# A change to a kernel

A Trainium2 kernel in raw Bass. Each change is traced through the code before it is run; then its result is given, and at the end why.

## The inputs

From the reference program:

~~~python
D_MODEL = 1024
BATCH = 1
SEQ = 128
DEPTH = 2
DEC_BATCH = 1
DEC_SEQ = 128
PAST_LEN = 128
GRID_W = 64
GLA_HEADS = 4
GLA_DK = 64
GLA_DV = 128
GLA_KEY = GLA_HEADS * GLA_DK
GLA_VAL = GLA_HEADS * GLA_DV
GLA_GATE_RANK = 16
GLA_GATE_NORM = 16.0
GLA_CHUNK = 64
CONV_CH = 256
CONV_WIDTH = 31
NA_HEADS = 4
NA_HD = 64
NA_DIM = NA_HEADS * NA_HD
NA_WIN_ROWS = 8
NA_WIN_COLS = 16
NA_QBLOCK = 16
NA_KBLOCK = NA_QBLOCK + NA_WIN_COLS
MIX_WIDTH = GLA_VAL + CONV_CH + NA_DIM
IN_SPLITS = (GLA_KEY, GLA_KEY, GLA_VAL, GLA_VAL, 2 * GLA_GATE_RANK, 2 * CONV_CH, NA_DIM, NA_DIM, NA_DIM)
IN_WIDTH = 2 * GLA_KEY + 2 * GLA_VAL + 2 * GLA_GATE_RANK + 2 * CONV_CH + 3 * NA_DIM
N_EXPERTS = 64
TOP_K = 8
N_GROUPS = 8
TOPK_GROUPS = 4
EXPERT_DIM = 256
SHARED_DIM = 256
ROUTED_SCALE = 2.5
MOE_BLOCK = 128
EPS = 1e-6
kernel_name = 'hybrid_gla_conv_natten_moe_diffusion_step'
~~~

The reference program's inputs, by name, type and shape:

~~~text
x_prompt: float32 [1, 128, 1024]
x_sample: float32 [1, 128, 1024]
state_gla: float32 [1, 2, 2, 4, 64, 128]
cache_na_k: float32 [1, 2, 4, 128, 64]
cache_na_v: float32 [1, 2, 4, 128, 64]
c: float32 [1, 1024]
c_ctx: float32 [1024]
w_ada: float32 [2, 1024, 6144]
b_ada: float32 [2, 6144]
norm_mix: float32 [2, 1024]
norm_ffn: float32 [2, 1024]
w_in: float32 [2, 1024, 2848]
gla_w_gate: float32 [2, 2, 16, 256]
gla_b_gate: float32 [2, 2, 256]
gla_out_norm: float32 [2, 128]
conv_dw: float32 [2, 31, 256]
conv_dw_b: float32 [2, 256]
conv_ln_g: float32 [2, 256]
conv_ln_b: float32 [2, 256]
conv_pw: float32 [2, 256, 256]
na_q_norm: float32 [2, 64]
na_k_norm: float32 [2, 64]
na_rpb: float32 [2, 4, 15, 31]
w_out: float32 [2, 1024, 1024]
router_w: float32 [2, 1024, 64]
router_bias: float32 [2, 64]
exp_w_gate: float32 [2, 64, 1024, 256]
exp_w_up: float32 [2, 64, 1024, 256]
exp_w_down: float32 [2, 64, 256, 1024]
sh_w_gate: float32 [2, 1024, 256]
sh_w_up: float32 [2, 1024, 256]
sh_w_down: float32 [2, 256, 1024]
~~~

## The kernel

This version passes the check below. Parts that the changes do not touch are left out, as marked.

~~~python
import concourse.bass as bass
from concourse import mybir
F32 = mybir.dt.float32
BF16 = mybir.dt.bfloat16
ALU = mybir.AluOpType
ACT = mybir.ActivationFunctionType
AX = mybir.AxisListType
P = 128
D = 1024
KT = D // P
DEPTH = 2
STREAMS = 2
# ... lines 13 to 26 left out
EXPERTS = 64
# ... lines 28 to 31 left out
FF = 256
ROUTED_SCALE = 2.5
# ... lines 34 to 36 left out
SLOTS = 4
SLOT = 3 * KT * FF
# ... lines 39 to 42 left out
PRE_SLOTS = 3
C_ADA = len(IN_CHUNKS)
C_OUT = C_ADA + ADA_CHUNKS
C_SH = C_OUT + OUT_CHUNKS
PRE = C_SH + 1
# ... lines 48 to 52 left out
UNITS_IN += [(2, 0, 512, False, st) for st in range(STREAMS)]
UNITS_IN += [(3, c0, w, False, st) for st in range(STREAMS) for c0, w in ((0, 512), (512, 256))]
UNITS_IN += [(4, 0, 512, False, st) for st in range(STREAMS)]
# ... lines 56 to 81 stand in the diff
    row = flat[layer, first:first + 1]
    ap = [list(d) for d in row.ap]
    return bass.AP(row.tensor, row.offset, [[1, GRID_W], [RPB_COLS, 2], [1, GRID_W]])
def expert_slot(e):
    return (e + 2) % SLOTS
def build(nc, A):
    def sb(name, shape, dt=F32):
        return nc.alloc_sbuf_tensor(name, shape, dt)
    s = {name: nc.alloc_semaphore(name) for name in SIGNALS}
    ring = sb("ring", [P, SLOTS, SLOT])
# ... lines 92 to 106 left out
    sm = sb("sm", [P, 256])
    ident = sb("ident", [P, P])
# ... lines 109 to 124 left out
    gk = sb("gk", [P, DK])
    wpw = sb("wpw", [P, 2, CONV_CH])
# ... lines 127 to 137 stand in the diff
            self.base, self.at = base, 0
        def take(self, n):
            self.at += n
# ... lines 141 to 161 left out
    X = hT[:, :, :].rearrange("p k n -> p (k n)").rearrange("p (b l n) -> p b l n", b=2, n=P)
# ... lines 163 to 165 left out
    cSq = tm[:, 4:8, :].rearrange("p (s a) n -> p s (a n)", s=2)
    g2 = cat[:, :, :].rearrange("p k n -> p (k n)").rearrange("p (s n) -> p s n", s=2)
# ... lines 168 to 184 stand in the diff
    biased = naf[:, 128:256].rearrange("p (s n) -> p s n", s=2)
    chosen = naf[:, 256:384].rearrange("p (s n) -> p s n", s=2)
    top = naf[:, 384:512].rearrange("p (s g n) -> p s g n", s=2, n=8)
# ... lines 188 to 197 stand in the diff
    order = naf[0:EXPERTS, 1284:1348]
    order_i = naf[0:EXPERTS, 1348:1412].bitcast(mybir.dt.int32)
    load_rank = naf[0:EXPERTS, 1412:1413]
    sel = naf[:, 964:1092].rearrange("p (s e) -> p s e", s=2)
    rank, best = (naf[:, at:at + 16].rearrange("p (s n) -> p s n", s=2) for at in (656, 672))
    tot = naf[:, 688:690]
    ps = nc.alloc_psum_tensor("ps", [P, 8, 512], F32)
    def bank(b, lo=0, hi=512):
        return ps[:, b, lo:hi]
# ... lines 207 to 215 left out
    def number(view, pattern, base=0, mult=0):
        step(nc.gpsimd.iota(view, pattern, base=base, channel_multiplier=mult,
                            allow_small_or_imprecise_dtypes=True))
# ... lines 219 to 223 left out
        for kt in range(KT):
# ... lines 225 to 232 left out
    def load_bias(eng, which, lo, hi, sem):
        for c in range(4):
            eng.dma_start(ada[32 * c + 2:32 * c + 3, lo:hi, :],
                          A["b_ada"][bass.ds(which, 1), :].rearrange("l (n c m) -> l n c m", c=4, m=P)[:, lo:hi, c, :])\
# ... lines 237 to 250 stand in the diff
            keep(flip[:], ALU.not_equal, 1.0, -(P - 1), [[1, P]], 1)
            for c in range(4):
# ... lines 253 to 309 left out
    def pre_slot(n):
        return n % PRE_SLOTS
    def pre_loaded(eng, n):
        eng.wait_ge(chunk_in[pre_slot(n)], 16 * (n // PRE_SLOTS + 1))
    def load_gate_up(eng, slot, weights, sem):
        for j, w in enumerate(weights):
            dma_in(eng, slot[:, KT * FF * j:KT * FF * (j + 1)].rearrange("p (k n) -> p k n", k=KT),
                   w.rearrange("(p k) n -> p k n", k=KT), sem)
    def load_down(eng, slot, w, sem):
        dma_in(eng, slot[:, 2 * KT * FF:SLOT].rearrange("p (j n) -> p j n", j=2),
               w.rearrange("(p j) n -> p j n", j=2), sem)
    def gate_up(slot, k):
        return slot[:, 0:2 * KT * FF].rearrange("p (a k n) -> p a k n", a=2, k=KT)[:, :, k, :]
    def down(slot, j, half):
        return slot[:, 2 * KT * FF:SLOT].rearrange("p (j n) -> p j n", j=2)[:, j, 512 * half:512 * (half + 1)]
    def chunk_used(eng, n):
        if n < C_ADA:
            eng.wait_ge(s["proj_done"], LAST_UNIT[n] + 1)
        elif n < C_OUT:
            eng.wait_ge(s["ada_done"], n - C_ADA + 1)
        elif n < C_SH:
            eng.wait_ge(s["mix_shown"], 2 * (n - C_OUT + 1))
# ... lines 332 to 338 stand in the diff
    following = (layer + 1) % DEPTH
    with nc.Block() as block:
        @block.sync
        def _(sp):
            dma_in(sp, gbc[:], A["norm_mix"][bass.ds(layer, 1), :].partition_broadcast(P)[:, 0, :], s["norm_in"])
            for n in range(PRE):
                if n >= PRE_SLOTS:
                    chunk_used(sp, n - PRE_SLOTS)
                slot = ring[:, pre_slot(n), :]
                sem = chunk_in[pre_slot(n)]
# ... lines 349 to 352 left out
                elif n < C_ADA:
                    c0, cw = IN_CHUNKS[n]
                    dma_in(sp, slot[:, 0:KT * cw].rearrange("p (k n) -> p k n", k=KT),
                           A["w_in"][layer, :, c0:c0 + cw].rearrange("(p k) n -> p k n", k=KT), sem)
# ... lines 357 to 388 left out
                if n == PRE_SLOTS:
                    for half in range(2):
                        for hh in range(HEADS):
                            sp.dma_start(
                                biasr[64 * half:64 * (half + 1), hh, :].rearrange("p (r k) -> p r k", k=GRID_W),
                                rpb_window(A["na_rpb"], layer, hh, half)).then_inc(s["attn_in"], 16)
                    for a, name in enumerate(("cache_na_k", "cache_na_v")):
# ... lines 396 to 429 stand in the diff
            link(nc.vector.tensor_tensor(t, r0, r0, ALU.mult))
            link(nc.vector.tensor_tensor(t, t, v, ALU.mult))
            link(nc.vector.tensor_scalar(t, t, -0.5, 1.5, ALU.mult, ALU.add))
            link(nc.vector.tensor_tensor(r, r0, t, ALU.mult))
        def rsqrt_act(act, link, k, v, r0):
            act.wait_ge(s["var_ready"], k + 1)
            link(nc.scalar.activation(r0, v, ACT.Ln))
            nc.scalar.activation(r0, r0, ACT.Exp, scale=-0.5).then_inc(s["root_ready"], 1)
        def numbers(k, part):
            at, n = ((0, 2), (20, 16), (10, 2), (100, 4), (120, 4), (140, 2))[k]
# ... lines 440 to 463 left out
        def _(pe):
            mm = nc.tensor.matmul
# ... lines 466 to 712 left out
            for st in range(STREAMS):
                for kt in range(KT):
                    last = mm(bank(4 + st), hT[:, kt, P * st:P * (st + 1)], gate_up(shared, kt),
                              start=(kt == 0), stop=(kt == KT - 1))
                last.then_inc(s["sh_gu"], 1)
# ... lines 718 to 726 stand in the diff
                    pe.wait_ge(s["tables_kept"], 1)
                    for a in range(4):
                        last = mm(bank(7, EXPERTS * a, EXPERTS * (a + 1)), tables[:, a, :], order, start=True, stop=True)
                    last.then_inc(s["sorted_shown"], 1)
            pe.wait_ge(s["places"], 1)
            for b in range(4):
                mm(bank(b), zero[:], mf[:, 0:4, :].rearrange("p l n -> p (l n)"), start=True, stop=False,
                   skip_group_check=True)
            def gather(X_bank, onehot, half):
                for k in range(KT // 2):
                    for st in range(STREAMS):
                        for part in range(3):
                            last = mm(bank(X_bank, P * k, P * (k + 1)), hs[:, part, st, KT // 2 * half + k, :],
# ... lines 740 to 771 stand in the diff
            gather(6, G[0], 0).then_inc(s["X_shown"], 1)
            for st in range(STREAMS):
                pe.wait_ge(s["sh_act"], st + 1)
                a_in = acts[:, st, :].rearrange("t (p j) -> t j p", j=2)
# ... lines 776 to 778 left out
            pe.wait_ge(s["X_kept"], 1)
            gather(6, G[0], 1).then_inc(s["X_shown"], 1)
            for st in range(STREAMS):
                pe.wait_ge(s["sh_kept"], st + 1)
                for half in range(2):
                    for j in range(2):
# ... lines 785 to 855 stand in the diff
            def link(ins):
                count[0] += 1
                ins.then_inc(s["act_step"], 1)
                act.wait_ge(s["act_step"], count[0])
            def two(b):
                return ps[:, b:b + 2, :].rearrange("p b n -> p (b n)")
            def squares(k):
# ... lines 863 to 867 left out
                last.then_inc(s["square_done"], 1)
# ... lines 869 to 995 left out
            for st in range(STREAMS):
                if st == 1:
                    act.wait_ge(s["tables_shown"], 1)
                    nc.scalar.copy(tables, ps[0:EXPERTS, 6, :].rearrange("p (a n) -> p a n", a=4))\
                      .then_inc(s["tables_kept"], 1)
                act.wait_ge(s["sh_gu"], st + 1)
                nc.scalar.activation(silu[:, st, :], bank(4 + st, 0, FF), ACT.Silu).then_inc(s["sh_silu"], 1)
            def keep_X(b, half):
                return nc.scalar.copy(X_e[:, b, KT // 2 * half:KT // 2 * (half + 1), :],
                                      bank(6).rearrange("p (k n) -> p k n", n=P))
            act.wait_ge(s["X_shown"], 1)
            keep_X(0, 0).then_inc(s["X_kept"], 1)
            for st in range(STREAMS):
                act.wait_ge(s["sh_turned"], st + 1)
                nc.scalar.copy(sh_actT[:, st, :], bank(4 + st, 0, FF)).then_inc(s["sh_kept"], 1)
            act.wait_ge(s["X_shown"], 2)
# ... lines 1012 to 1055 stand in the diff
            def link(ins):
                count[0] += 1
                ins.then_inc(s["dve_step"], 1)
                dve.wait_ge(s["dve_step"], count[0])
            tt, ts, stt = nc.vector.tensor_tensor, nc.vector.tensor_scalar, nc.vector.scalar_tensor_tensor
# ... lines 1061 to 1063 left out
            def modulate(k, norm):
                dve.wait_ge(s["square_done"], k + 1)
                rsqrt_dve(dve, link, norm, *[numbers(norm, j) for j in range(5)], 1.0 / D)
                dve.wait_ge(s["norm_in"], 16 * (k + 1))
                for st in range(STREAMS):
# ... lines 1069 to 1072 left out
                    tt(h[:, st, :], h[:, st, :], two(4 * st + 2), ALU.add).then_inc(s["h_ready"], 1)
# ... lines 1074 to 1184 left out
                    nc.vector.tensor_copy(t, bank((4, 5, 0, 1)[u])).then_inc(s["dve_step"], 1)
# ... lines 1186 to 1215 left out
            for st in range(STREAMS):
                last = nc.vector.match_replace(out=chosen[:, st, :], in_to_replace=best[:, st, :],
# ... lines 1218 to 1229 stand in the diff
                link(stt(out=place[:, st, 0:EXPERTS], in0=bank(2, 64 * st, 64 * (st + 1)), scalar=1.0,
                         in1=sel[:, st, :], op0=ALU.add, op1=ALU.mult))
                link(ts(place[:, st, 0:EXPERTS], place[:, st, 0:EXPERTS], -1.0, None, ALU.add))
            link(nc.vector.tensor_copy(own_load, ps[0:EXPERTS, 2, 192:192 + EXPERTS]))
# ... lines 1234 to 1325 stand in the diff
        @block.gpsimd
        def _(pool):
# ... lines 1328 to 1423 left out
~~~

## The check

Each version is built for the chip and then run in the instruction-level simulator with its race detector on. The run must end, and the outputs must be finite and agree with the reference within bounds. A version can fail by a data race, a semaphore race, a deadlock, NaN or inf, wrong values, a read of memory that it has not written, or a refusal by the build. The simulator fills memory that was never written with NaN and refuses most reads of bytes that still belong to an earlier tile. The race detector takes semaphore waits and drains, with what follows from them, as order. Queue order serves between TensorE's matmuls and transposes, except in the row-tile case below; on another engine it does not order a compute instruction's write after an earlier compute instruction's read, whatever the distance. It also counts as data races, when nothing orders them, two engines on one PSUM bank and 32-partition quadrant, reads included; two matmuls from different row tiles of one tiling mode into one bank and quadrant; and two Pool instructions in which different Q7 cores both read or both write the same 16 partitions, the cores being counted from each operand's start partition. A wait on an engine's compute instruction covers its earlier compute instructions. Most reads of SBUF or PSUM bytes last written under another tensor's name are refused, padding included.

## Change 1, to the kernel above

~~~diff
--- before.py
+++ after.py
@@ -56,26 +56,41 @@
 LAST_UNIT = [max(u for u, unit in enumerate(UNITS_IN) if unit[0] == c) for c in range(len(IN_CHUNKS))]
 PROJ_BANKS = (2, 3, 6, 7)
 STORES = 4
-CAP = (64, 64)
-FIRST = (0, CAP[0])
-TILES = ((0, 64, 0), (64, 64, 1))
-SKEW = CAP[0] // CAP[1]
-PASSES = STREAMS * P // CAP[1]
-EPAIRS = EXPERTS // 2
-TURN = SLOTS // 2
+TILE = 32
+WIDTHS = [(4,), (1, 1, 1, 1), (2, 2), (3, 1), (2, 2), (1, 1, 1, 1), (3, 1), (2, 2), (2, 2), (1, 1, 1, 1),
+          (3, 1), (2, 2), (2, 2), (1, 1, 1, 1), (3, 1), (2, 2), (2, 2), (3, 1), (1, 1, 1, 1), (2, 2), (3, 1),
+          (2, 1, 1), (2, 2), (3, 1), (2, 2), (1, 1, 1, 1)]
+PASSES = len(WIDTHS)
+WIDE = [sum(ws.count(w) for ws in WIDTHS) for w in range(5)]
+def placed():
+    at = {w: sum(WIDE[w + 1:]) for w in range(1, 5)}
+    experts = []
+    for ws in WIDTHS:
+        first = 0
+        experts.append([])
+        for w in ws:
+            experts[-1].append((at[w], first, w))
+            at[w] += 1
+            first += w
+    return experts
+PLACED = placed()
+LOADED = [(p, r) for p, experts in enumerate(PLACED) for r, first, w in experts]
+EXPERT_PASS = [p for p, r in LOADED]
+assert sorted(r for p, r in LOADED) == list(range(EXPERTS)) and all(sum(ws) == P // TILE for ws in WIDTHS)
+LEFT_ROUNDS = 2
 R_DW, R_DWB, R_LNG, R_LNB, R_ON, R_QN, R_KN, R_END = 0, 31, 32, 33, 34, 35, 36, 37
 SIGNALS = """x_loaded c_loaded const_set const_step matrices c_sig c_step first_in0 first_in1
 first_in2 first_in3 first_done first_kept first_bias bias_next small_in vec_in norm_in attn_in shared_in chunk_in0 chunk_in1 chunk_in2
-expert_in0 expert_in1 expert_in2 expert_in3 act_step dve_step ada_done ada_kept bias_in square_done var_ready
+gate_in0 gate_in1 gate_in2 gate_in3 down_in0 down_in1 down_in2 down_in3 act_step dve_step ada_done ada_kept bias_in square_done var_ready
 root_ready mod_shown h_ready hT_shown hT_ready vec_shown vec_ready proj_done proj_kept z_shown la_log la_ready
 conv_sig tap conv_ready convT_shown ctok_ready convB_shown conv_neg cact_ready pw_shown cat_conv nq_ready
 kco_ready nT_shown nT_ready bias_ready scores_shown max_ready p_exp p_ready pT_shown pT_ready pv_shown cat_na
 gg_sig decay_shown E_ready X_ready pair_shown masked att_ready o_shown go_ready goT_shown cat_gla st_pre
 st_exp kd_ready st_shown st_kept mix_shown x_mid logits_shown scored g2_shown g2_kept stored y_out hs1 hs2 hs3 ordered tables_shown
-tables_kept sorted_shown order_ready over_want
+tables_kept sorted_shown order_ready
 rest1 rest2 chosen_ready counted places sh_gu sh_silu sh_act sh_turned sh_kept sh_done G_ready
-S_ready X_shown X_kept gu_done gu_free silu_done act_done turned turn_kept Y_shown Y_kept scattered over_G over_GS over_Xs
-over_Xk over_gu over_silu over_act over_turned over_kept over_Ys over_Yk over_done over_left""".split()
+S_ready X_shown X_kept gu_done silu_done act_done turned turn_kept Y_shown Y_kept scattered left_in left_hot left_G left_Xs
+left_Xk left_gu left_silu left_act left_turned left_kept left_Ys left_Yk left_done""".split()
 def rpb_window(rpb, layer, head, half):
     flat = rpb.rearrange("l h r c -> l (h r c)")
     first = head * RPB_HEAD + (WIN_ROWS - 2 + half) * RPB_COLS + (WIN_COLS - 1) - (GRID_W - 1)
@@ -127,11 +142,10 @@
     wr = sb("wr", [P, KT, EXPERTS])
     rbias = sb("rbias", [P, EXPERTS])
     hpad = sb("hpad", [P, 2, STREAMS, P + 2 * HALO])
-    gate = sb("gate", [P, STREAMS, EXPERTS + 4])
+    gate = sb("gate", [P, STREAMS, EXPERTS])
     ones = sb("ones", [P, P])
-    wanted = sb("wanted", [P, 2, P])
-    want = sb("want", [P, P])
-    rank_at = sb("rank_at", [P, EXPERTS])
+    wanted = sb("wanted", [P, LEFT_ROUNDS * P])
+    caps = sb("caps", [P, EXPERTS])
     expert_no = sb("expert_no", [P, EXPERTS])
     class Scratch:
         def __init__(self, base):
@@ -168,17 +182,15 @@
     silu = qT[:, :, :]
     acts = kT[:, :, :]
     turn = v[:, 0, :]
-    turn_over = v[:, 1, :]
     sh_actT = v[:, :, 0:FF]
     hs = mid[:, 2048:5120].bitcast(BF16).rearrange("p (c s k n) -> p c s k n", c=3, s=STREAMS, k=KT)
     X_e = h[:, :, :].rearrange("p s (k n) -> p s k n", k=KT)
     hTf = hT[:, :, :].rearrange("p k n -> p (k n)")
-    Y, Y_over = hTf[:, 0:D], hTf[:, D:2 * D]
+    Y = hTf[:, 0:D]
     tmf = tm[:].rearrange("p l n -> p (l n)")
     G = [tmf[:, 128 * b:128 * (b + 1)].bitcast(BF16).rearrange("p (s n) -> p s n", s=STREAMS)
-         for b in range(3)]
-    S = [tmf[:, 384 + 256 * b:384 + 256 * (b + 1)].rearrange("p (s n) -> p s n", s=STREAMS)
          for b in range(2)]
+    S = tmf[:, 384:640].rearrange("p (s n) -> p s n", s=STREAMS)
     tables = tmf[0:EXPERTS, 0:4 * P].rearrange("p (a n) -> p a n", a=4)
     naf = nax[:].rearrange("p s n -> p (s n)")
     scores = naf[:, 0:128].rearrange("p (s n) -> p s n", s=2)
@@ -188,10 +200,11 @@
     ties = naf[:, 1092:1220].rearrange("p (s g n) -> p s g n", s=2, n=8)
     beats = naf[:, 1220:1348].rearrange("p (s g n) -> p s g n", s=2, n=8)
     grp = naf[:, 640:656].rearrange("p (s g) -> p s g", s=2)
-    place = naf[:, 700:836].rearrange("p (s e) -> p s e", s=2)
+    place = naf[:, 700:828].rearrange("p (s e) -> p s e", s=2)
     load = naf[0:EXPERTS, 836:900]
-    most = naf[0:EXPERTS, 900:932]
-    most_i = naf[0:EXPERTS, 932:964].bitcast(mybir.dt.int32)
+    left_i = naf[0:EXPERTS, 900:964].bitcast(mybir.dt.int32)
+    any_left = naf[0:EXPERTS, 692:693]
+    any_left_i = naf[0:EXPERTS, 693:694].bitcast(mybir.dt.int32)
     own_load = naf[0:EXPERTS, 1092:1156]
     own_key = naf[0:EXPERTS, 1156:1220]
     keys = naf[0:EXPERTS, 1220:1284]
@@ -237,14 +250,13 @@
                .then_inc(sem, 16)
     CONSTANTS = ((cs, 0.0), (ident, 0.0), (flip, 0.0), (pick, 0.0), (mf, 1.0), (mb, 1.0), (suf, 1.0), (maskf, 1.0),
                  (maskb, 1.0), (maskr, 0.0), (tri8, 1.0), (zero, 0.0), (s0, 0.0), (wg, 0.0), (lrT, 1.0), (hpad, 0.0),
-                 (gate, 0.0), (ones, 1.0), (wanted[:, 1, 0:CAP[0]], float(CAP[0])), (wanted[:, 1, CAP[0]:], float(CAP[1])))
+                 (ones, 1.0)) + tuple(
+                     (caps[:, sum(WIDE[w + 1:]):sum(WIDE[w:])], float(TILE * w)) for w in range(1, 5))
     first_in = [s["first_in0"], s["first_in1"], s["first_in2"], s["first_in3"]]
     with nc.Block() as block:
         @block.gpsimd
         def _(pool):
-            for first, cap in zip(FIRST, CAP):
-                number(wanted[:, 0, first:first + cap], [[1, cap]])
-            number(rank_at[:], [[1, EXPERTS]])
+            number(wanted[:], [[1, LEFT_ROUNDS * P]])
             number(expert_no[:], [[0, EXPERTS]], mult=1)
             pool.wait_ge(s["const_set"], len(CONSTANTS))
             keep(ident[:], ALU.not_equal, 1.0, 0, [[-1, P]], 1)
@@ -332,7 +344,8 @@
         else:
             eng.wait_ge(s["sh_done"], STREAMS)
     chunk_in = [s["chunk_in0"], s["chunk_in1"], s["chunk_in2"]]
-    expert_in = [s["expert_in0"], s["expert_in1"], s["expert_in2"], s["expert_in3"]]
+    gate_in = [s["gate_in0"], s["gate_in1"], s["gate_in2"], s["gate_in3"]]
+    down_in = [s["down_in0"], s["down_in1"], s["down_in2"], s["down_in3"]]
     N_SMALL, N_VEC, N_ATTN = 18, 8, 2 * HEADS + 2
     layers = nc.Fori(0, DEPTH)
     layer = layers.__enter__()
@@ -396,34 +409,31 @@
                         dma_in(sp, kvc[:, a, :].rearrange("p (h d) -> p h d", h=HEADS),
                                A[name][0, layer].rearrange("h t d -> t h d"), s["attn_in"])
             sp.wait_ge(s["order_ready"], 1)
-            firsts = [sp.value_load(order_i[0:1, k:k + 1], min_val=0, max_val=EXPERTS - 1) for k in range(SLOTS)]
-            for k in range(SLOTS):
+            def gate_up_free(k):
                 slot = expert_slot(k)
-                if slot < PRE_SLOTS:
-                    last = max(n for n in range(PRE) if pre_slot(n) == slot)
-                    chunk_used(sp, last)
+                if k >= SLOTS:
+                    sp.wait_ge(s["gu_done"], EXPERT_PASS[k - SLOTS] + 1)
+                elif slot < PRE_SLOTS:
+                    chunk_used(sp, max(n for n in range(PRE) if pre_slot(n) == slot))
                 else:
                     sp.wait_ge(s["st_kept"], 1)
                     sp.wait_ge(s["go_ready"], STREAMS)
                     sp.wait_ge(s["stored"], 16 * STORES * (layer + 1))
-                e = firsts[k]
-                load_gate_up(sp, ring[:, slot, :],
-                             [A[w][layer, bass.ds(e, 1)][0] for w in ("exp_w_gate", "exp_w_up")], expert_in[slot])
-                load_down(sp, ring[:, slot, :], A["exp_w_down"][layer, bass.ds(e, 1)][0], expert_in[slot])
-            with sp.Fori(1, EXPERTS // SLOTS) as i:
-                for pair in range(TURN):
-                    e = [sp.value_load(order_i[0:1, bass.ds(i * SLOTS + q, 1)], min_val=0, max_val=EXPERTS - 1)
-                         for q in (2 * pair, 2 * pair + 1)]
-                    sp.wait_ge(s["gu_free"], i * TURN + pair - TURN + 1)
-                    for q in (2 * pair, 2 * pair + 1):
-                        load_gate_up(sp, ring[:, expert_slot(q), :],
-                                     [A[w][layer, bass.ds(e[q % 2], 1)][0] for w in ("exp_w_gate", "exp_w_up")],
-                                     expert_in[expert_slot(q)])
-                    sp.wait_ge(s["Y_shown"], i * (2 * TURN) + 2 * (pair - 1))
-                    sp.wait_ge(s["over_done"], i * (TURN * (PASSES - 1)) + (PASSES - 1) * (pair - 1))
-                    for q in (2 * pair, 2 * pair + 1):
-                        load_down(sp, ring[:, expert_slot(q), :],
-                                  A["exp_w_down"][layer, bass.ds(e[q % 2], 1)][0], expert_in[expert_slot(q)])
+            for p in range(PASSES):
+                wave = [k for k in range(EXPERTS) if EXPERT_PASS[k] == p]
+                e = {}
+                for k in wave:
+                    r = LOADED[k][1]
+                    e[k] = sp.value_load(order_i[0:1, r:r + 1], min_val=0, max_val=EXPERTS - 1)
+                    gate_up_free(k)
+                    load_gate_up(sp, ring[:, expert_slot(k), :],
+                                 [A[w][layer, bass.ds(e[k], 1)][0] for w in ("exp_w_gate", "exp_w_up")],
+                                 gate_in[expert_slot(k)])
+                for k in wave:
+                    if k >= SLOTS:
+                        sp.wait_ge(s["Y_shown"], 2 * EXPERT_PASS[k - SLOTS] + 2)
+                    load_down(sp, ring[:, expert_slot(k), :], A["exp_w_down"][layer, bass.ds(e[k], 1)][0],
+                              down_in[expert_slot(k)])
         def rsqrt_dve(dve, link, k, ss, v, r0, t, r, scale):
             nc.vector.tensor_scalar(v, ss, scale, EPS, ALU.mult, ALU.add).then_inc(s["var_ready"], 1)
             dve.wait_ge(s["root_ready"], k + 1)
@@ -718,9 +728,9 @@
                 if st == 0:
                     pe.wait_ge(s["ordered"], 1)
                     for st2 in range(STREAMS):
-                        nc.tensor.transpose(ps[0:EXPERTS, 6, P * st2:P * (st2 + 1)], place[:, st2, 0:EXPERTS], ident[:])
+                        nc.tensor.transpose(ps[0:EXPERTS, 6, P * st2:P * (st2 + 1)], place[:, st2, :], ident[:])
                         last = nc.tensor.transpose(ps[0:EXPERTS, 6, P * (2 + st2):P * (3 + st2)],
-                                                   gate[:, st2, 0:EXPERTS], ident[:])
+                                                   gate[:, st2, :], ident[:])
                     last.then_inc(s["tables_shown"], 1)
                     mm(ps[0:EXPERTS, 7, 256:256 + EXPERTS], expert_no[0:EXPERTS, :], order, start=True, stop=True)
                     mm(ps[0:EXPERTS, 7, 320:320 + EXPERTS], own_load, order, start=True, stop=True)
@@ -740,32 +750,36 @@
                                       onehot[:, st],
                                       start=(st == 0 and part == 0), stop=(st == STREAMS - 1 and part == 2))
                 return last
-            def gate_up_pair(b, slots):
+            def tiles(p):
+                k0 = EXPERT_PASS.index(p)
+                return [(TILE * (first + i), expert_slot(k0 + c))
+                        for c, (r, first, w) in enumerate(PLACED[p]) for i in range(w)]
+            def gate_up_pass(b, tiles):
                 for kt in range(KT):
-                    for first, n, c in TILES:
-                        last = mm(ps[first:first + n, 4, :], X_e[:, b, kt, first:first + n],
-                                  gate_up(ring[:, slots[c], :], kt), start=(kt == 0), stop=(kt == KT - 1))
+                    for first, slot in tiles:
+                        last = mm(ps[first:first + TILE, 4, :], X_e[:, b, kt, first:first + TILE],
+                                  gate_up(ring[:, slot, :], kt), start=(kt == 0), stop=(kt == KT - 1))
                 return last
-            def turn_pair(weights):
+            def turn_weights():
                 for st in range(STREAMS):
                     nc.tensor.transpose(bank(5, FF + P * st, FF + P * (st + 1)),
-                                        weights[:, st], ident[:])
-            def turn_acts(b):
-                a_in = acts[:, b, :].rearrange("t (p j) -> t j p", j=2)
+                                        S[:, st], ident[:])
+            def turn_acts():
+                a_in = acts[:, 0, :].rearrange("t (p j) -> t j p", j=2)
                 for j in range(2):
                     last = nc.tensor.transpose(bank(5, P * j, P * (j + 1)), a_in[:, j, :], ident[:])
                 return last
-            def down_pair(turned, slots, half):
+            def down_pass(tiles, half):
                 for j in range(2):
-                    for first, n, c in TILES:
-                        last = mm(ps[first:first + n, 7, :], turned[:, P * j + first:P * j + first + n],
-                                  down(ring[:, slots[c], :], j, half), start=(j == 0), stop=(j == 1))
+                    for first, slot in tiles:
+                        last = mm(ps[first:first + TILE, 7, :], turn[:, P * j + first:P * j + first + TILE],
+                                  down(ring[:, slot, :], j, half), start=(j == 0), stop=(j == 1))
                 return last
-            def scatter(turned, y):
+            def scatter():
                 for st in range(STREAMS):
                     for half in range(2):
-                        last = mm(bank(2 * st + half), turned[:, FF + P * st:FF + P * (st + 1)],
-                                  y[:, 512 * half:512 * (half + 1)], start=False, stop=False, skip_group_check=True)
+                        last = mm(bank(2 * st + half), turn[:, FF + P * st:FF + P * (st + 1)],
+                                  Y[:, 512 * half:512 * (half + 1)], start=False, stop=False, skip_group_check=True)
                 return last
             pe.wait_ge(s["G_ready"], 1)
             pe.wait_ge(s["hs3"], STREAMS)
@@ -785,71 +799,65 @@
                         last = mm(bank(2 * st + half), sh_actT[:, st, P * j:P * (j + 1)], down(shared, j, half),
                                   start=False, stop=False, skip_group_check=True)
                 last.then_inc(s["sh_done"], 1)
-            with pe.Fori(0, EPAIRS // TURN) as i:
-                for q in range(TURN):
-                    slots = (expert_slot(2 * q), expert_slot(2 * q + 1))
-                    tokens = pe.value_load(most_i[0:1, bass.ds(i * TURN + q, 1)], min_val=0, max_val=SKEW * STREAMS * P)
-                    for c in range(2):
-                        pe.wait_ge(expert_in[slots[c]], i * 48 + 48)
-                    pe.wait_ge(s["X_kept"], i * (2 * TURN) + 2 * q + 2)
-                    gate_up_pair(q, slots).then_inc(s["gu_done"], 1)
-                    pe.wait_ge(s["Y_kept"], i * (2 * TURN) + 2 * q + 2)
-                    scatter(turn, Y).then_inc(s["scattered"], 1)
-                    pe.wait_ge(s["S_ready"], i * TURN + q + 1)
-                    turn_pair(S[0])
-                    pe.wait_ge(s["act_done"], i * TURN + q + 1)
-                    turn_acts(0).then_inc(s["turned"], 1)
-                    with pe.If(tokens < CAP[0] + 1):
-                        pe.wait_ge(s["gu_done"], i * TURN + q + 1)
-                        pe.sem_inc(s["gu_free"], 1)
-                    pe.wait_ge(s["G_ready"], i * TURN + q + 2)
+            for p in range(PASSES):
+                q = p % 2
+                used = [EXPERT_PASS.index(p) + c for c in range(len(PLACED[p]))]
+                for k in used:
+                    pe.wait_ge(gate_in[expert_slot(k)], 32 * (k // SLOTS + 1))
+                pe.wait_ge(s["X_kept"], 2 * p + 2)
+                gate_up_pass(q, tiles(p)).then_inc(s["gu_done"], 1)
+                if p:
+                    pe.wait_ge(s["Y_kept"], 2 * p)
+                    scatter().then_inc(s["scattered"], 1)
+                pe.wait_ge(s["S_ready"], p + 1)
+                turn_weights()
+                pe.wait_ge(s["act_done"], p + 1)
+                turn_acts().then_inc(s["turned"], 1)
+                if p + 1 < PASSES:
+                    pe.wait_ge(s["G_ready"], p + 2)
                     gather(6, G[1 - q], 0).then_inc(s["X_shown"], 1)
-                    pe.wait_ge(s["turn_kept"], i * TURN + q + 1)
-                    down_pair(turn, slots, 0).then_inc(s["Y_shown"], 1)
-                    pe.wait_ge(s["X_kept"], i * (2 * TURN) + 2 * q + 3)
+                for k in used:
+                    pe.wait_ge(down_in[expert_slot(k)], 16 * (k // SLOTS + 1))
+                pe.wait_ge(s["turn_kept"], p + 1)
+                down_pass(tiles(p), 0).then_inc(s["Y_shown"], 1)
+                if p + 1 < PASSES:
+                    pe.wait_ge(s["X_kept"], 2 * p + 3)
                     gather(6, G[1 - q], 1).then_inc(s["X_shown"], 1)
-                    pe.wait_ge(s["Y_kept"], i * (2 * TURN) + 2 * q + 3)
-                    down_pair(turn, slots, 1).then_inc(s["Y_shown"], 1)
-                    def further(r):
-                        m = (i * TURN + q) * (PASSES - 1) + r
-                        pe.wait_ge(s["X_kept"], i * (2 * TURN) + 2 * q + 4)
-                        pe.wait_ge(s["Y_kept"], i * (2 * TURN) + 2 * q + 4)
-                        pe.wait_ge(s["over_GS"], m)
-                        gather(6, G[2], 0).then_inc(s["over_Xs"], 1)
-                        pe.wait_ge(s["over_Xk"], m * 2 - 1)
-                        gather(6, G[2], 1).then_inc(s["over_Xs"], 1)
-                        turn_pair(S[1])
-                        pe.wait_ge(s["over_Xk"], m * 2)
-                        gate_up_pair(q, slots).then_inc(s["over_gu"], 1)
-                        pe.wait_ge(s["over_act"], m)
-                        turn_acts(1).then_inc(s["over_turned"], 1)
-                        pe.wait_ge(s["over_kept"], m)
-                        down_pair(turn_over, slots, 0).then_inc(s["over_Ys"], 1)
-                        pe.wait_ge(s["over_Yk"], m * 2 - 1)
-                        down_pair(turn_over, slots, 1).then_inc(s["over_Ys"], 1)
-                        pe.wait_ge(s["over_Yk"], m * 2)
-                        scatter(turn_over, Y_over).then_inc(s["over_done"], 1)
-                        pe.wait_ge(s["over_done"], m)
-                        pe.sem_inc(s["over_left"], 1)
-                    def skipped(k):
-                        for name, n in (("over_Xs", 2), ("over_gu", 1), ("over_turned", 1), ("over_Ys", 2),
-                                        ("over_done", 1)):
-                            pe.sem_inc(s[name], n * k)
-                    with pe.If(tokens > CAP[0]):
-                        further(1)
-                        with pe.If(tokens > 2 * CAP[0]):
-                            with pe.Fori(2, PASSES) as r:
-                                with pe.If(tokens > r * CAP[0]):
-                                    further(r)
-                                with pe.Else():
-                                    skipped(1)
+                pe.wait_ge(s["Y_kept"], 2 * p + 1)
+                down_pass(tiles(p), 1).then_inc(s["Y_shown"], 1)
+            pe.wait_ge(s["Y_kept"], 2 * PASSES)
+            scatter().then_inc(s["scattered"], 1)
+            left_any = pe.value_load(any_left_i[0:1, 0:1], min_val=0, max_val=STREAMS * P)
+            with pe.If(left_any > 0):
+                pe.wait_ge(s["scattered"], PASSES)
+                pe.sem_inc(s["left_done"], 1)
+                left_tiles = [(TILE * i, 0) for i in range(P // TILE)]
+                with pe.Fori(0, EXPERTS) as k:
+                    tokens = pe.value_load(left_i[0:1, bass.ds(k, 1)], min_val=0, max_val=STREAMS * P)
+                    for r in range(LEFT_ROUNDS):
+                        m = k * LEFT_ROUNDS + r + 1
+                        with pe.If(tokens > P * r):
+                            pe.wait_ge(s["left_G"], m)
+                            gather(6, G[0], 0).then_inc(s["left_Xs"], 1)
+                            turn_weights()
+                            pe.wait_ge(s["left_Xk"], m * 2 - 1)
+                            gather(6, G[0], 1).then_inc(s["left_Xs"], 1)
+                            pe.wait_ge(s["left_Xk"], m * 2)
+                            pe.wait_ge(s["left_in"], k * 48 + 48)
+                            gate_up_pass(0, left_tiles).then_inc(s["left_gu"], 1)
+                            pe.wait_ge(s["left_act"], m)
+                            turn_acts().then_inc(s["left_turned"], 1)
+                            pe.wait_ge(s["left_kept"], m)
+                            down_pass(left_tiles, 0).then_inc(s["left_Ys"], 1)
+                            pe.wait_ge(s["left_Yk"], m * 2 - 1)
+                            down_pass(left_tiles, 1).then_inc(s["left_Ys"], 1)
+                            pe.wait_ge(s["left_Yk"], m * 2)
+                            scatter().then_inc(s["left_done"], 1)
+                            pe.wait_ge(s["left_done"], m + 1)
                         with pe.Else():
-                            skipped(PASSES - 2)
-                        pe.sem_inc(s["gu_free"], 1)
-                    with pe.Else():
-                        skipped(PASSES - 1)
-            pe.wait_ge(s["Y_kept"], 2 * EPAIRS + 2)
-            scatter(turn, Y).then_inc(s["scattered"], 1)
+                            for name, n in (("left_Xs", 2), ("left_gu", 1), ("left_turned", 1), ("left_Ys", 2),
+                                            ("left_done", 1)):
+                                pe.sem_inc(s[name], n)
         @block.scalar
         def _(act):
             count = [0]
@@ -1012,44 +1020,42 @@
             keep_X(0, 1).then_inc(s["X_kept"], 1)
             act.wait_ge(s["sh_done"], STREAMS)
             act.wait_ge(s["places"], 1)
-            with act.Fori(0, EPAIRS // TURN) as i:
-                for q in range(TURN):
-                    act.wait_ge(s["gu_done"], i * TURN + q + 1)
-                    act.wait_ge(s["sh_act"], STREAMS)
-                    nc.scalar.activation(silu[:, 0, :], bank(4, 0, FF), ACT.Silu).then_inc(s["silu_done"], 1)
-                    act.wait_ge(s["turned"], i * TURN + q + 1)
-                    nc.scalar.copy(turn, bank(5)).then_inc(s["turn_kept"], 1)
+            for p in range(PASSES):
+                act.wait_ge(s["gu_done"], p + 1)
+                act.wait_ge(s["sh_act"], STREAMS)
+                nc.scalar.activation(silu[:, 0, :], bank(4, 0, FF), ACT.Silu).then_inc(s["silu_done"], 1)
+                act.wait_ge(s["turned"], p + 1)
+                nc.scalar.copy(turn, bank(5)).then_inc(s["turn_kept"], 1)
+                if p + 1 < PASSES:
                     for half in range(2):
-                        act.wait_ge(s["X_shown"], i * (2 * TURN) + 2 * q + 3 + half)
-                        keep_X(1 - q, half).then_inc(s["X_kept"], 1)
-                    tokens = act.value_load(most_i[0:1, bass.ds(i * TURN + q, 1)], min_val=0, max_val=SKEW * STREAMS * P)
-                    def further(r):
-                        m = (i * TURN + q) * (PASSES - 1) + r
-                        for half in range(2):
-                            act.wait_ge(s["over_Xs"], m * 2 - 1 + half)
-                            keep_X(q, half).then_inc(s["over_Xk"], 1)
-                        act.wait_ge(s["over_gu"], m)
-                        nc.scalar.activation(silu[:, 1, :], bank(4, 0, FF), ACT.Silu)\
-                          .then_inc(s["over_silu"], 1)
-                        act.wait_ge(s["over_turned"], m)
-                        nc.scalar.copy(turn_over, bank(5)).then_inc(s["over_kept"], 1)
-                        act.wait_ge(s["over_done"], m)
-                        act.sem_inc(s["over_left"], 1)
-                    def skipped(k):
-                        for name, n in (("over_Xk", 2), ("over_silu", 1), ("over_kept", 1)):
-                            act.sem_inc(s[name], n * k)
-                    with act.If(tokens > CAP[0]):
-                        further(1)
-                        with act.If(tokens > 2 * CAP[0]):
-                            with act.Fori(2, PASSES) as r:
-                                with act.If(tokens > r * CAP[0]):
-                                    further(r)
-                                with act.Else():
-                                    skipped(1)
+                        act.wait_ge(s["X_shown"], 2 * p + 3 + half)
+                        keep_X(1 - p % 2, half).then_inc(s["X_kept"], 1)
+            left_any = act.value_load(any_left_i[0:1, 0:1], min_val=0, max_val=STREAMS * P)
+            with act.If(left_any > 0):
+                with act.Fori(0, EXPERTS) as k:
+                    tokens = act.value_load(left_i[0:1, bass.ds(k, 1)], min_val=0, max_val=STREAMS * P)
+                    for r in range(LEFT_ROUNDS):
+                        m = k * LEFT_ROUNDS + r + 1
+                        with act.If(tokens > P * r):
+                            act.wait_ge(s["left_done"], m)
+                            if r == 0:
+                                e = act.value_load(order_i[0:1, bass.ds(k, 1)], min_val=0, max_val=EXPERTS - 1)
+                                load_gate_up(act, ring[:, 0, :],
+                                             [A[w][layer, bass.ds(e, 1)][0] for w in ("exp_w_gate", "exp_w_up")],
+                                             s["left_in"])
+                                load_down(act, ring[:, 0, :], A["exp_w_down"][layer, bass.ds(e, 1)][0], s["left_in"])
+                            for half in range(2):
+                                act.wait_ge(s["left_Xs"], m * 2 - 1 + half)
+                                keep_X(0, half).then_inc(s["left_Xk"], 1)
+                            act.wait_ge(s["left_gu"], m)
+                            nc.scalar.activation(silu[:, 0, :], bank(4, 0, FF), ACT.Silu).then_inc(s["left_silu"], 1)
+                            act.wait_ge(s["left_turned"], m)
+                            nc.scalar.copy(turn, bank(5)).then_inc(s["left_kept"], 1)
                         with act.Else():
-                            skipped(PASSES - 2)
-                    with act.Else():
-                        skipped(PASSES - 1)
+                            for name, n in (("left_Xk", 2), ("left_silu", 1), ("left_kept", 1)):
+                                act.sem_inc(s[name], n)
+                            if r == 0:
+                                act.sem_inc(s["left_in"], 48)
         @block.vector
         def _(dve):
             count = [0]
@@ -1218,12 +1224,12 @@
                                                in_values=biased[:, st, :], imm_value=3 * NEVER)
             link(last)
             link(ts(sel, chosen, 2 * NEVER, None, ALU.is_lt))
-            nc.vector.memset(place[:, :, EXPERTS:], -1.0).then_inc(s["chosen_ready"], 1)
+            nc.vector.memset(sm[:, 177:178], 0.0).then_inc(s["chosen_ready"], 1)
             link(tt(chosen, sel, scores, ALU.mult))
             link(nc.vector.tensor_reduce(tot, chosen, AX.X, ALU.add))
             link(nc.vector.reciprocal(tot, tot))
             for st in range(STREAMS):
-                last = ts(gate[:, st, 0:EXPERTS], chosen[:, st, :], tot[:, st:st + 1], ROUTED_SCALE, ALU.mult, ALU.mult)
+                last = ts(gate[:, st, :], chosen[:, st, :], tot[:, st:st + 1], ROUTED_SCALE, ALU.mult, ALU.mult)
             link(last)
             dve.wait_ge(s["counted"], 1)
             for st in range(STREAMS):
@@ -1234,92 +1240,91 @@
             link(stt(out=own_key, in0=own_load, scalar=-float(EXPERTS), in1=expert_no[0:EXPERTS, :], op0=ALU.mult,
                      op1=ALU.add))
             link(ts(keys, ps[0:EXPERTS, 2, 128:128 + EXPERTS], -float(EXPERTS), None, ALU.mult))
-            link(tt(keys, keys, wanted[0:EXPERTS, 0, 0:EXPERTS], ALU.add))
+            link(tt(keys, keys, wanted[0:EXPERTS, 0:EXPERTS], ALU.add))
             link(tt(keys, own_key, keys, ALU.is_gt))
             link(nc.vector.tensor_reduce(load_rank, keys, AX.X, ALU.add))
-            ts(order, rank_at[0:EXPERTS, :], load_rank, None, ALU.is_equal).then_inc(s["ordered"], 1)
+            ts(order, wanted[0:EXPERTS, 0:EXPERTS], load_rank, None, ALU.is_equal).then_inc(s["ordered"], 1)
             dve.wait_ge(s["sorted_shown"], 1)
             nc.vector.tensor_copy(order_i, ps[0:EXPERTS, 7, 256:256 + EXPERTS]).then_inc(s["order_ready"], 1)
             link(nc.vector.tensor_copy(load, ps[0:EXPERTS, 7, 320:320 + EXPERTS]))
-            link(stt(out=most, in0=load[:, 1::2], scalar=float(SKEW), in1=load[:, 0::2], op0=ALU.mult, op1=ALU.max))
-            nc.vector.tensor_copy(most_i, most)
-            nc.vector.tensor_copy(place[:, :, 0:EXPERTS], bank(7, 0, 128).rearrange("p (s e) -> p s e", s=STREAMS))
-            nc.vector.tensor_copy(gate[:, :, 0:EXPERTS], bank(7, 128, 256).rearrange("p (s e) -> p s e", s=STREAMS))\
+            link(tt(load, load, caps[0:EXPERTS, :], ALU.subtract))
+            link(ts(load, load, 0.0, None, ALU.max))
+            nc.vector.tensor_copy(left_i, load)
+            link(nc.vector.tensor_reduce(any_left, load, AX.X, ALU.max))
+            nc.vector.tensor_copy(any_left_i, any_left)
+            nc.vector.tensor_copy(place, bank(7, 0, 128).rearrange("p (s e) -> p s e", s=STREAMS))
+            nc.vector.tensor_copy(gate[:], bank(7, 128, 256).rearrange("p (s e) -> p s e", s=STREAMS))\
               .then_inc(s["places"], 1)
-            def onehot(out, pair, places):
-                for c, (first, cap) in enumerate(zip(FIRST, CAP)):
-                    last = tt(out[:, :, first:first + cap],
-                              places[:, first:first + cap].unsqueeze(1).broadcast_to([P, STREAMS, cap]),
-                              place[:, :, bass.ds(pair * 2 + c, 1)].broadcast_to([P, STREAMS, cap]), ALU.is_equal)
+            def runs(p):
+                out = []
+                for r, first, w in PLACED[p]:
+                    if out and out[-1][0] + out[-1][3] == r and out[-1][2] == w:
+                        out[-1][3] += 1
+                    else:
+                        out.append([r, first, w, 1])
+                return [(r, TILE * first, TILE * w, n) for r, first, w, n in out]
+            def spread(t, r, cap, n):
+                return t[:, :, r:r + n].unsqueeze(3).broadcast_to([P, STREAMS, n, cap])
+            def onehot(out, p):
+                for r, first, cap, n in runs(p):
+                    last = tt(out[:, :, first:first + n * cap].rearrange("p s (n c) -> p s n c", n=n),
+                              wanted[:, 0:cap].unsqueeze(1).unsqueeze(1).broadcast_to([P, STREAMS, n, cap]),
+                              spread(place, r, cap, n), ALU.is_equal)
                 return last
-            def weigh(out, places, pair):
-                for c, (first, cap) in enumerate(zip(FIRST, CAP)):
-                    last = tt(out[:, :, first:first + cap], places[:, :, first:first + cap],
-                              gate[:, :, bass.ds(pair * 2 + c, 1)].broadcast_to([P, STREAMS, cap]), ALU.mult)
+            def weigh(hot, p):
+                for r, first, cap, n in runs(p):
+                    last = tt(S[:, :, first:first + n * cap].rearrange("p s (n c) -> p s n c", n=n),
+                              hot[:, :, first:first + n * cap].rearrange("p s (n c) -> p s n c", n=n),
+                              spread(gate, r, cap, n), ALU.mult)
                 return last
             dve.wait_ge(s["places"], 1)
-            onehot(G[0], 0, wanted[:, 0, :]).then_inc(s["G_ready"], 1)
-            onehot(G[1], 1, wanted[:, 0, :]).then_inc(s["G_ready"], 1)
+            onehot(G[0], 0).then_inc(s["G_ready"], 1)
+            onehot(G[1], 1).then_inc(s["G_ready"], 1)
             dve.wait_ge(s["G_ready"], 1)
-            weigh(S[0], G[0], 0).then_inc(s["S_ready"], 1)
+            weigh(G[0], 0).then_inc(s["S_ready"], 1)
             for st in range(STREAMS):
                 dve.wait_ge(s["sh_silu"], st + 1)
                 tt(acts[:, st, :], silu[:, st, :], bank(4 + st, FF, 2 * FF), ALU.mult).then_inc(s["sh_act"], 1)
-            dve.wait_ge(s["sh_gu"], STREAMS)
-            nc.vector.memset(Y[:, 0:512], 0.0).then_inc(s["Y_kept"], 1)
-            nc.vector.memset(Y[:, 512:1024], 0.0).then_inc(s["Y_kept"], 1)
             dve.wait_ge(s["sh_turned"], STREAMS)
-            with dve.Fori(0, EPAIRS // TURN) as i:
-                for q in range(TURN):
-                    pair = i * TURN + q
-                    dve.wait_ge(s["silu_done"], i * TURN + q + 1)
-                    tt(acts[:, 0, :], silu[:, 0, :], bank(4, FF, 2 * FF), ALU.mult).then_inc(s["act_done"], 1)
-                    dve.wait_ge(s["Y_shown"], i * (2 * TURN) + 2 * q + 1)
-                    nc.vector.tensor_copy(Y[:, 0:512], bank(7)).then_inc(s["Y_kept"], 1)
-                    dve.wait_ge(s["G_ready"], i * TURN + q + 2)
-                    weigh(S[0], G[1 - q], pair + 1).then_inc(s["S_ready"], 1)
-                    dve.wait_ge(s["S_ready"], i * TURN + q + 1)
-                    onehot(G[q], pair + 2, wanted[:, 0, :]).then_inc(s["G_ready"], 1)
-                    dve.wait_ge(s["Y_shown"], i * (2 * TURN) + 2 * q + 2)
-                    nc.vector.tensor_copy(Y[:, 512:1024], bank(7)).then_inc(s["Y_kept"], 1)
-                    tokens = dve.value_load(most_i[0:1, bass.ds(i * TURN + q, 1)], min_val=0, max_val=SKEW * STREAMS * P)
-                    def further(r):
-                        m = (i * TURN + q) * (PASSES - 1) + r
-                        steps = pair * PASSES + r
-                        dve.wait_ge(s["over_want"], steps)
-                        tt(want[:], want[:], wanted[:, 1, :], ALU.add).then_inc(s["over_want"], 1)
-                        dve.wait_ge(s["over_want"], steps + 1)
-                        onehot(G[2], pair, want).then_inc(s["over_G"], 1)
-                        dve.wait_ge(s["over_G"], m)
-                        weigh(S[1], G[2], pair).then_inc(s["over_GS"], 1)
-                        dve.wait_ge(s["over_silu"], m)
-                        tt(acts[:, 1, :], silu[:, 1, :], bank(4, FF, 2 * FF), ALU.mult)\
-                          .then_inc(s["over_act"], 1)
-                        for half in range(2):
-                            dve.wait_ge(s["over_Ys"], m * 2 - 1 + half)
-                            nc.vector.tensor_copy(Y_over[:, 512 * half:512 * (half + 1)], bank(7))\
-                              .then_inc(s["over_Yk"], 1)
-                        dve.wait_ge(s["over_done"], m)
-                        dve.sem_inc(s["over_left"], 1)
-                    def skipped(k):
-                        for name, n in (("over_want", 1), ("over_G", 1), ("over_GS", 1), ("over_act", 1),
-                                        ("over_Yk", 2)):
-                            dve.sem_inc(s[name], n * k)
-                    with dve.If(tokens > CAP[0]):
-                        nc.vector.tensor_copy(want[:], wanted[:, 0, :]).then_inc(s["over_want"], 1)
-                        further(1)
-                        with dve.If(tokens > 2 * CAP[0]):
-                            with dve.Fori(2, PASSES) as r:
-                                with dve.If(tokens > r * CAP[0]):
-                                    further(r)
-                                with dve.Else():
-                                    skipped(1)
+            for p in range(PASSES):
+                dve.wait_ge(s["silu_done"], p + 1)
+                tt(acts[:, 0, :], silu[:, 0, :], bank(4, FF, 2 * FF), ALU.mult).then_inc(s["act_done"], 1)
+                dve.wait_ge(s["Y_shown"], 2 * p + 1)
+                nc.vector.tensor_copy(Y[:, 0:512], bank(7)).then_inc(s["Y_kept"], 1)
+                if p + 1 < PASSES:
+                    dve.wait_ge(s["G_ready"], p + 2)
+                    weigh(G[(p + 1) % 2], p + 1).then_inc(s["S_ready"], 1)
+                if p + 2 < PASSES:
+                    dve.wait_ge(s["S_ready"], p + 1)
+                    onehot(G[p % 2], p + 2).then_inc(s["G_ready"], 1)
+                dve.wait_ge(s["Y_shown"], 2 * p + 2)
+                nc.vector.tensor_copy(Y[:, 512:1024], bank(7)).then_inc(s["Y_kept"], 1)
+            left_any = dve.value_load(any_left_i[0:1, 0:1], min_val=0, max_val=STREAMS * P)
+            with dve.If(left_any > 0):
+                link(tt(place, place, caps[:].unsqueeze(1).broadcast_to([P, STREAMS, EXPERTS]), ALU.subtract))
+                with dve.Fori(0, EXPERTS) as k:
+                    tokens = dve.value_load(left_i[0:1, bass.ds(k, 1)], min_val=0, max_val=STREAMS * P)
+                    for r in range(LEFT_ROUNDS):
+                        m = k * LEFT_ROUNDS + r + 1
+                        with dve.If(tokens > P * r):
+                            dve.wait_ge(s["left_done"], m)
+                            tt(G[0], wanted[:, P * r:P * (r + 1)].unsqueeze(1).broadcast_to([P, STREAMS, P]),
+                               place[:, :, bass.ds(k, 1)].broadcast_to([P, STREAMS, P]), ALU.is_equal)\
+                              .then_inc(s["left_hot"], 1)
+                            dve.wait_ge(s["left_hot"], m)
+                            tt(S, G[0], gate[:, :, bass.ds(k, 1)].broadcast_to([P, STREAMS, P]), ALU.mult)\
+                              .then_inc(s["left_G"], 1)
+                            dve.wait_ge(s["left_silu"], m)
+                            tt(acts[:, 0, :], silu[:, 0, :], bank(4, FF, 2 * FF), ALU.mult).then_inc(s["left_act"], 1)
+                            for half in range(2):
+                                dve.wait_ge(s["left_Ys"], m * 2 - 1 + half)
+                                nc.vector.tensor_copy(Y[:, 512 * half:512 * (half + 1)], bank(7))\
+                                  .then_inc(s["left_Yk"], 1)
                         with dve.Else():
-                            skipped(PASSES - 2)
-                    with dve.Else():
-                        dve.sem_inc(s["over_want"], 1)
-                        skipped(PASSES - 1)
-            dve.wait_ge(s["scattered"], EPAIRS + 1)
+                            for name, n in (("left_hot", 1), ("left_G", 1), ("left_act", 1), ("left_Yk", 2)):
+                                dve.sem_inc(s[name], n)
+                dve.wait_ge(s["left_done"], LEFT_ROUNDS * EXPERTS + 1)
+            dve.wait_ge(s["scattered"], PASSES)
             for st in range(STREAMS):
                 link(tt(tmflat, two(2 * st), g2[:, st, :], ALU.mult))
                 link(tt(x[:, st, :], x[:, st, :], tmflat, ALU.add))
~~~

### Trace

1. Hunks in order.
   - Constants: TILE, WIDTHS, PLACED, EXPERT_PASS and LEFT_ROUNDS replace CAP and TILES. The `over_*` signals, `gu_free` and `expert_in*` give way to `left_*`, `gate_in*` and `down_in*`.
   - Buffers: `gate` and `place` lose padding, `wanted` becomes [P,256], `caps` is new, `want` and `rank_at` go. There are two G, one S and one Y. `left_i`, `any_left` and `any_left_i` are new.
   - SP: 26 unrolled load waves.
   - PE: 32-row tiles in banks 4 and 7, unrolled passes, and a guarded leftover loop.
   - ACT: the same, with leftover loads into ring slot 0.
   - DVE: new routing tables, `onehot` and `weigh` over runs, unrolled passes, and a guarded leftover loop.

2. Do the widths cover the experts? The rows of WIDTHS hold 25, 26 and 13 experts, which is 64 in 10 + 11 + 5 = 26 passes. By width there is 1 of four tiles, 7 of three, 23 of two and 33 of one. Ranks begin at 0, 1, 8 and 31. The `caps` slices 0:1, 1:8, 8:31 and 31:64 match, and every pass sums to four tiles, so the asserts hold.

3. Are the new small views disjoint? `place` is 700:828, `load` 836:900, `left_i` 900:964, `sel` 964:1092, `tot` 688:690, and the new scalars sit at 692 and 693. They are disjoint. `any_left` is written by the linked reduce and `any_left_i` by a copy before the instruction that increments `places`; PE, ACT and DVE wait on `places` before they load it. The memset of `sm[:, 177:178]` lies past the printed `numbers` bases.

4. SP slots. Pass 0 has k=0 in slot 2. Pass 1 has k=1..4 in slots 3, 0, 1, 2. The gate load of k=4 waits `gu_done` 1 and its down load waits `Y_shown` 2, both from pass 0, whose loads were issued earlier. In a middle pass k-4 always belongs to an earlier pass, since a pass holds at most four experts. The last, k=63, waits 32*16 on gate and 16*16 on down, matching the 16th use of its slot. Each slot has one load set in flight per semaphore, so the multiples of 16 mean full landing. No cycle appears. Whether 64 unrolled `value_load`s fit the registers cannot be settled from the printed lines.

5. Operands. `onehot` uses a partition dim plus three free dims, s, n and c, in each input. The Trainium skill describes tensor_tensor with three 3-D patterns, and partitions are carried apart, so it fits. `runs` gives (2,2) one run with n=2, (3,1) two runs, and (2,1,1) two runs. Fp32 and bf16 mix as in the old one-hots.

6. PE tiles. Outputs start at partitions 0, 32, 64 and 96, each with K=128, so these are column tiles with no different row tiles. The skill's PSUM page puts a `start` clear on bank × written quadrants, so the four open groups in bank 4 or 7 do not clear one another.

7. Steady state.
   - Pass 0: no scatter. Bank 7 was released by `places`, banks 4 and 5 by `sh_kept`. DVE makes `Y_kept` 1 and 2.
   - Pass 1: PE waits `Y_kept` 2, scatters, then turns S after `S_ready` 2.
   - Is S overwritten early? `weigh` for p+1 follows `Y_shown` 2p+1, which PE issues after `turn_weights`.
   - Is G? `onehot` for p+2 follows `S_ready` p+1, and PE finished that gather in the previous pass.
   - `turn` is rewritten after `turned` p+1, behind the scatter of p-1. X_e[1-q] is rewritten after `gu_done` p+1, behind its last reader.
   - Pass 25: no gather. The final scatter gives 25 + 1 = 26 `scattered`, as DVE waits.
   The removed zeroing of Y matches the new counts.

8. Leftover arithmetic. At most 256 - 32 = 224 tokens remain, so two rounds suffice. Unchosen places become negative and match nothing. `left_done` is 1 + 128 = 129, equal to `LEFT_ROUNDS * EXPERTS + 1`.

9. Leftover skip increments on ACT: after `nc.scalar.copy(turn, bank(5)).then_inc(s["left_kept"], 1)` for k=0, r=0, a leftover of at most 128 sends r=1 into `act.sem_inc(s[name], n)`, which includes `left_kept`. Nothing waits for the copy first; `act.wait_ge(s["left_done"], m)` stands only in the taken branch. The skill's PSUM page says sequencer semaphore ops can fire while an engine instruction is in flight. PE's wait `left_kept` m can then be met by the skip's increment. The removed code ended `further` with a wait on `over_done`. DVE has the same with `left_Yk`: the skip adds 2 while the last Y copy may be in flight. So a taken leftover branch holds a semaphore race.

10. And if the branch is not taken? DVE has `with dve.If(left_any > 0):` and directly inside it `link(tt(place, place, caps[:]...))`. `link` does `count[0] += 1` in Python while the kernel is built, always. The matching `ins.then_inc(s["dve_step"], 1)` runs only when the branch is taken. Is there a balancing Else? The only `dve.Else()` pairs with `dve.If(tokens > P * r)`, and its increments are `left_hot`, `left_G`, `left_act` and `left_Yk`, never `dve_step`. The outer If has no Else.

11. Follow it with numbers. Let count be C before the If. With `left_any` = 0, `dve_step` stays C and count is C+1. Next comes `dve.wait_ge(s["scattered"], PASSES)`, which passes. Then `link(tt(tmflat, two(2 * st), g2[:, st, :], ALU.mult))` raises `dve_step` to C+1 and waits for C+2. The following instruction sits behind that wait and no printed line on another engine increments `dve_step`. DVE stops for ever, in the first layer that has no leftovers. The old guarded branch used `over_want` with an explicit skip increment and never `link`.

12. Which branch do the inputs take? The capacities are 128 for the top rank, 96 for the next seven, 64 down to rank 30 and 32 for the rest, against a mean load of 32. They look chosen so that nothing is left over, which is the untaken case. Loads cannot be computed here; with leftovers in both layers the race of step 9 is met instead.

13. Weighing. The pass pipeline closes, and both outcomes of the `left_any` branch carry a fault. With no leftovers the hang is certain on every schedule; with leftovers the early skip increments race. Since the widths seem to fit the loads, the forecast is a hang on `dve_step` after the expert passes, with a semaphore race as the second possibility.

Verdict before the run: it deadlocks (chance of passing: 7 in 100).

### Result

The version deadlocked.

~~~text
DeadlockException: Deadlock detected!
simulate(): machine quiescent with 8 timeline(s) still parked — deadlock:
  Core 0: DVE waits for an instruction of its own.
  The program has branches, so an instruction said to be still to come may never run.
  Core 0: DVE is stuck at I-7876 (TensorTensor, kernel.py:1330): dve_step (Sem132) is 112 and must be >= 113. DVE I-6961 (TensorTensor, kernel.py:440) adds 1 on each pass of its loop, and DVE is stuck in that loop at I-7876; 115 more instructions would add to it.
  Core 0: PE is stuck at I-8154 (EventSemaphore): barrier_Pool_Activation_PE_DVE_SP_release (Sem97) is 0 and must be >= 1. PL I-8161 (EventSemaphore, just before kernel.py:1400) would add 4, but comes 1 instruction after I-8160, where PL is stuck; 2 more instructions would add to it.
  Core 0: PL is stuck at I-8160 (EventSemaphore, just before kernel.py:1400): barrier_Pool_Activation_PE_DVE_SP_gather (Sem96) is 3 and must be >= 4. DVE I-8155 (Drain, just after kernel.py:1330) would add 1, but comes 4 instructions after I-7876, where DVE is stuck; 11 more instructions would add to it.
  Core 0: SP is stuck at I-8158 (EventSemaphore, just after kernel.py:321): barrier_Pool_Activation_PE_DVE_SP_release (Sem97) is 0 and must be >= 1. PL I-8161 (EventSemaphore, just before kernel.py:1400) would add 4, but comes 1 instruction after I-8160, where PL is stuck; 2 more instructions w
~~~

## Trying a fix

Steps 10 and 11 found this: the message's `dve_step` 112 against 113 is their C+1 against C+2, with C = 111. The untaken path of `left_any` must supply the one increment that `link` counted; no other printed `link` sits in a conditional branch.

~~~diff
--- before.py
+++ after.py
@@ -1325,4 +1325,6 @@
                                 dve.sem_inc(s[name], n)
                 dve.wait_ge(s["left_done"], LEFT_ROUNDS * EXPERTS + 1)
+            with dve.Else():
+                dve.sem_inc(s["dve_step"], 1)
             dve.wait_ge(s["scattered"], PASSES)
             for st in range(STREAMS):
~~~

Both paths now add one to `dve_step`, so the first multiply after the branch brings it to 113. The earlier linked instructions were each waited for, so the increment in the Else stands in for none of them. The race of step 9 remains in the taken path and would show if either layer has leftovers. The output values are also still unseen. The widths suggest that both layers take the Else, so a pass is likely. Chance of passing: 77 in 100.

The patched version passed the check.

The pass confirms that the added Else lets DVE meet the `dve_step` wait; the patched version was not run on a chip. The patch cures the hang and gives up nothing of the change. Another place would be the branch itself: a signal other than `dve_step` for the subtract, waited for only there. The pass means that both layers took the Else, since the race of step 9 would otherwise have been reported; the taken path was not run, so that race is not cleared.

## Why change 1 failed

The deciding rule comes from the code: a count kept while the kernel is built must match the increments made on every runtime path, as long as a later wait uses that count. Before the change, `want` was copied and `over_want` raised inside the branch, and the Else raised `over_want` too, so `dve_step` had no part in it. A chip would hang too, since its DVE wait could not be met either.

The trace in hindsight. Steps 10 and 11 decided it and hold: "always" against "only when the branch is taken", then C+1 against C+2.

The result settles step 12's doubt for one layer at least: the branch was not taken there. Step 12 took that from the look of the capacities, a guess.

The race of step 9 stands unchanged in the patched version: `left_kept` and `left_Yk` are still raised in the inner Else without a wait. Such an increment is ordered neither after PE's wait nor after the copy's increment that the wait counts. The failing layer did not reach it, and the passing run cannot have taken the branch in any layer, or the race would have been reported.

Resets of semaphores between layers rest on left-out lines or unseen builder behaviour. The register doubt of step 4 is settled: the version was built and reached the simulator with its 64 unrolled `value_load`s, and the patch leaves them as they are.

To carry over. When a helper that counts increments in Python is called inside a runtime If, check that the path not taken raises the semaphore by the same amount, or that no later wait uses that count.
